# A change to a kernel

A Trainium2 kernel in Tile. Each change is traced through the code before it is run; then its result is given, and at the end why.

## The reference

~~~python
import jax, jax.numpy as jnp
from jax import lax
import numpy as np
D_MODEL = 1024
BATCH = 1
SEQ = 1024
DEPTH = 1
SB_HEADS = 8
SB_HEAD_DIM = 64
SB_WIDTH = SB_HEADS * SB_HEAD_DIM
Q_BLOCK = 128
CONV_GROUPS = 8
CONV_GROUP_DIM = 64
CONV_WIDTH = CONV_GROUPS * CONV_GROUP_DIM
CONV_KSIZE = 3
N_BRANCHES = 2
N_GROUPS = 4
EXPERTS_PER_GROUP = 8
N_EXPERTS = N_GROUPS * EXPERTS_PER_GROUP
TOP_K_IN_GROUP = 2
D_EXPERT = 256
NORM_EPS = 1e-6
IN_SIZES = (SB_WIDTH, SB_WIDTH, SB_WIDTH, CONV_WIDTH, CONV_WIDTH, CONV_WIDTH, D_MODEL, D_MODEL)
IN_PROJ_WIDTH = sum(IN_SIZES)
IN_SPLITS = tuple(int(s) for s in np.cumsum(IN_SIZES)[:-1])
kernel_name = "hybrid_stickbreak_shortconv_hmoe"
def rms_norm(x, g):
    xf = x.astype(jnp.float32)
    y = xf * lax.rsqrt(jnp.mean(xf * xf, axis=-1, keepdims=True) + NORM_EPS)
    return (y * g.astype(jnp.float32)).astype(x.dtype)
def stick_breaking_attention(q, k, v):
    B, H, S, dh = q.shape
    n_blocks = S // Q_BLOCK
    scale = SB_HEAD_DIM ** -0.5
    kf = k.astype(jnp.float32)
    vf = v.astype(jnp.float32)
    key_pos = jnp.arange(S)
    def one_block(i):
        start = i * Q_BLOCK
        qb = lax.dynamic_slice_in_dim(q, start, Q_BLOCK, axis=2).astype(jnp.float32)
        z = jnp.einsum('bhqd,bhkd->bhqk', qb, kf) * scale
        q_pos = start + jnp.arange(Q_BLOCK)
        mask = key_pos[None, :] < q_pos[:, None]
        neg_log_1m_beta = jnp.where(mask, jax.nn.softplus(z), 0.0)
        tail = lax.cumsum(neg_log_1m_beta, axis=3, reverse=True) - neg_log_1m_beta
        a = jnp.where(mask, jnp.exp(jax.nn.log_sigmoid(z) - tail), 0.0)
        return jnp.einsum('bhqk,bhkd->bhqd', a, vf)
    out = lax.map(one_block, jnp.arange(n_blocks))
    out = jnp.transpose(out, (1, 0, 3, 2, 4)).reshape(B, S, H * dh)
    return out.astype(q.dtype)
def short_conv_mixer(b_gate, c_gate, u, conv_w):
    S = u.shape[1]
    cu = c_gate * u
    cu_pad = jnp.pad(cu, ((0, 0), (CONV_KSIZE - 1, 0), (0, 0)))
    y = conv_w[0] * cu_pad[:, 0:S]
    for j in range(1, CONV_KSIZE):
        y = y + conv_w[j] * cu_pad[:, j:j + S]
    return b_gate * y
def hierarchical_moe(h, w_rg, b_rg, w_re, b_re, w_gate, w_up, w_down):
    N = h.shape[0]
    hf = h.astype(jnp.float32)
    g_logits = hf @ w_rg.astype(jnp.float32) + b_rg.astype(jnp.float32)
    g_prob = jax.nn.softmax(g_logits, axis=-1)
    _, g_idx = lax.top_k(g_logits, 1)
    g_w = jnp.take_along_axis(g_prob, g_idx, axis=-1)
    e_logits = (hf @ w_re.astype(jnp.float32) + b_re.astype(jnp.float32)).reshape(N, N_GROUPS, EXPERTS_PER_GROUP)
    e_in_group = jnp.take_along_axis(e_logits, g_idx[:, :, None], axis=1)[:, 0]
    top_v, top_i = lax.top_k(e_in_group, TOP_K_IN_GROUP)
    top_w = jax.nn.softmax(top_v, axis=-1)
    within = jnp.sum(jax.nn.one_hot(top_i, EXPERTS_PER_GROUP, dtype=jnp.float32) * top_w[..., None], axis=1)
    combine = (jax.nn.one_hot(g_idx[:, 0], N_GROUPS, dtype=jnp.float32)[:, :, None]
               * within[:, None, :] * g_w[:, :, None]).astype(h.dtype)
    y = jnp.zeros_like(h)
    for g in range(N_GROUPS):
        sl = slice(g * EXPERTS_PER_GROUP, (g + 1) * EXPERTS_PER_GROUP)
        act = jax.nn.silu(jnp.einsum('nd,edf->nef', h, w_gate[sl])) * jnp.einsum('nd,edf->nef', h, w_up[sl])
        act = act * combine[:, g, :, None]
        y = y + jnp.einsum('nef,efd->nd', act, w_down[sl])
    return y
def setup_inputs(seed: int = 0) -> dict:
    key = jax.random.key(seed)
    ks = jax.random.split(key, 20)
    f32 = jnp.float32
    nrm = lambda k, shape, fan_in: jax.random.normal(k, shape, f32) * (fan_in ** -0.5)
    gain = lambda k, shape: 1.0 + 0.05 * jax.random.normal(k, shape, f32)
    return {
        "x": jax.random.normal(ks[0], (BATCH, SEQ, D_MODEL), f32),
        "norm_mix_g": gain(ks[1], (DEPTH, D_MODEL)),
        "w_in": nrm(ks[2], (DEPTH, D_MODEL, IN_PROJ_WIDTH), D_MODEL),
        "q_norm_g": gain(ks[3], (DEPTH, SB_HEAD_DIM)),
        "k_norm_g": gain(ks[4], (DEPTH, SB_HEAD_DIM)),
        "conv_w": nrm(ks[5], (DEPTH, CONV_KSIZE, CONV_WIDTH), CONV_KSIZE),
        "w_sb_branch": nrm(ks[6], (DEPTH, SB_WIDTH, D_MODEL), SB_WIDTH),
        "w_conv_branch": nrm(ks[7], (DEPTH, CONV_WIDTH, D_MODEL), CONV_WIDTH),
        "w_out": nrm(ks[8], (DEPTH, D_MODEL, D_MODEL), D_MODEL),
        "norm_ffn_g": gain(ks[9], (DEPTH, D_MODEL)),
        "w_router_group": nrm(ks[10], (DEPTH, D_MODEL, N_GROUPS), D_MODEL),
        "b_router_group": 0.01 * jax.random.normal(ks[11], (DEPTH, N_GROUPS), f32),
        "w_router_expert": nrm(ks[12], (DEPTH, D_MODEL, N_EXPERTS), D_MODEL),
        "b_router_expert": 0.01 * jax.random.normal(ks[13], (DEPTH, N_EXPERTS), f32),
        "w_gate_e": nrm(ks[14], (DEPTH, N_EXPERTS, D_MODEL, D_EXPERT), D_MODEL),
        "w_up_e": nrm(ks[15], (DEPTH, N_EXPERTS, D_MODEL, D_EXPERT), D_MODEL),
        "w_down_e": nrm(ks[16], (DEPTH, N_EXPERTS, D_EXPERT, D_MODEL), D_EXPERT),
    }
def reference(x, norm_mix_g, w_in, q_norm_g, k_norm_g, conv_w, w_sb_branch, w_conv_branch,
              w_out, norm_ffn_g, w_router_group, b_router_group, w_router_expert,
              b_router_expert, w_gate_e, w_up_e, w_down_e):
    B, S, D = x.shape
    for l in range(DEPTH):
        h = rms_norm(x, norm_mix_g[l])
        proj = h @ w_in[l]
        q, k, v, c_b, c_c, c_u, g_a, g_b = jnp.split(proj, IN_SPLITS, axis=-1)
        q = rms_norm(q.reshape(B, S, SB_HEADS, SB_HEAD_DIM), q_norm_g[l]).transpose(0, 2, 1, 3)
        k = rms_norm(k.reshape(B, S, SB_HEADS, SB_HEAD_DIM), k_norm_g[l]).transpose(0, 2, 1, 3)
        v = v.reshape(B, S, SB_HEADS, SB_HEAD_DIM).transpose(0, 2, 1, 3)
        branch_a = stick_breaking_attention(q, k, v) @ w_sb_branch[l]
        branch_b = short_conv_mixer(c_b, c_c, c_u, conv_w[l]) @ w_conv_branch[l]
        merged = jax.nn.sigmoid(g_a) * branch_a + jax.nn.sigmoid(g_b) * branch_b
        x = x + merged @ w_out[l]
        h2 = rms_norm(x, norm_ffn_g[l]).reshape(B * S, D)
        y = hierarchical_moe(h2, w_router_group[l], b_router_group[l], w_router_expert[l],
                             b_router_expert[l], w_gate_e[l], w_up_e[l], w_down_e[l])
        x = x + y.reshape(B, S, D)
    return x
_drawn_inputs = setup_inputs
def setup_inputs(seed=0):
    import zlib
    import numpy as np
    out = dict(_drawn_inputs(seed))
    spreads = {}
    factors = {'q_norm_g': 2.741, 'k_norm_g': 3.267, 'b_router_group': 4.12, 'b_router_expert': 3.675}
    for name, (base, spread) in spreads.items():
        noise = np.random.default_rng([zlib.crc32(name.encode()), seed]).standard_normal(out[name].shape)
        drawn = base * np.exp(spread * noise) if base else spread * noise
        out[name] = __import__('jax').numpy.asarray(drawn.astype(out[name].dtype))
    for name, factor in factors.items():
        out[name] = (out[name] * factor).astype(out[name].dtype)
    return out
~~~

## The kernel

This version passes the check below. Parts that the changes do not touch are left out, as marked.

~~~python
from contextlib import ExitStack
import concourse.bass as bass
import concourse.tile as tile
from concourse import mybir
from concourse._compat import with_exitstack
import concourse._compat as _compat
def _warn_once_fixed(msg, *args, **kwargs):
    pass
_compat.warn_once_per_call_stack = _warn_once_fixed
_compat.log.warn_once_per_call_stack = _warn_once_fixed
try:
    bass.log.warn_once_per_call_stack = _warn_once_fixed
except Exception:
    pass
F32 = mybir.dt.float32
F32R = mybir.dt.float32r
BF16 = mybir.dt.bfloat16
I32 = mybir.dt.int32
AF = mybir.ActivationFunctionType
OP = mybir.AluOpType
AX = mybir.AxisListType
D = 1024
N = 1024
NH = 8
DH = 64
NE = 32
DE = 256
EPS = 1e-6
SLOTS = 96
NEG = -1.0e30
# ... lines 31 to 37 left out
):
    nc = tc.nc
    V, S, G, T, Y = nc.vector, nc.scalar, nc.gpsimd, nc.tensor, nc.sync
    ctx.enter_context(tc.manual_schedule())
    def pool(name, side="left", bufs=1, space=None):
        kw = dict(space=space) if space is not None else dict(reuse_waits="tile")
        return tc.alloc_tile_pool(name=name, bufs=bufs, side=side, **kw)
    consts = pool("consts")
    psum = pool("psum", space=bass.MemoryType.PSUM)
    dram = pool("dram", space=bass.MemoryType.DRAM)
    PS = psum.tile([128, 8, 512], F32, name="PS")
    h2d = dram.tile([N, D], F32, name="h2d")
    x2 = x.rearrange("b n d -> (b n) d")
    win = w_in[0]
    def mm(o, a, b, start, stop):
        T.matmul(o, a, b, start=start, stop=stop)
    def mm3(o, aH, aL, bH, bL, start, stop):
        mm(o, aH, bH, start, False)
        mm(o, aH, bL, False, False)
        mm(o, aL, bH, False, stop)
    def bcast_row(ap, n):
        return bass.AP(tensor=ap.tensor, offset=ap.offset, ap=[[0, 128], [1, n]])
    wp = pool("wp")
    WH = wp.tile([128, 3072], F32R, name="WH")
    WL = wp.tile([128, 3072], F32R, name="WL")
# ... lines 63 to 66 left out
    VT0 = vtp.tile([128, 8, 2, 128], F32R, name="vt0")
    hTp = pool("hT")
    hH = hTp.tile([128, 8, N], F32R, name="hH")
    hL = hTp.tile([128, 8, N], F32R, name="hL")
    xp = pool("xp", side="right")
    XT = [xp.tile([128, D], F32, name=f"x{t}") for t in range(8)]
    XN = [xp.tile([128, D], F32, name=f"xn{t}") for t in range(2)]
    xsq = xp.tile([128, D], F32, name="xsq")
    rows = consts.tile([28, 128], F32, name="rows")
    gq = consts.tile([128, 2, DH], F32, name="gq")
    Y.dma_start(XT[0], x2[0:128, :])
    Y.dma_start(rows[0:8], norm_mix_g[0].rearrange("(k p) -> k p", p=128))
    Y.dma_start(rows[8:20], conv_w[0].rearrange("j (b c) -> (j b) c", c=128))
    Y.dma_start(rows[20:28], norm_ffn_g[0].rearrange("(k p) -> k p", p=128))
    jp = xp.tile([128, 256], F32, name="jp")
    G.iota(jp, pattern=[[1, 256]], base=0, channel_multiplier=-1, allow_small_or_imprecise_dtypes=True)
    identF = consts.tile([128, 128], F32, name="identF")
    V.tensor_scalar(identF, jp[:, 0:128], 0.0, None, op0=OP.is_equal)
    cols = consts.tile([128, 28], F32, name="cols")
    T.transpose(PS[:, 7, 0:28], rows, identF[0:28, 0:28])
    V.tensor_copy(cols, PS[:, 7, 0:28])
    g1 = cols[:, 0:8]
    identR = consts.tile([128, 128], F32R, name="identR")
    identB = consts.tile([128, 128], BF16, name="identB")
    maskB = consts.tile([128, 256], BF16, name="maskB")
    beforeB = consts.tile([128, 128], BF16, name="beforeB")
    onesB = consts.tile([128, 128], BF16, name="onesB")
    gqk = consts.tile([128, DH], F32, name="gqk")
    def more_consts():
        V.tensor_copy(identR, identF)
        V.tensor_copy(identB, identF)
        V.tensor_scalar(maskB, jp, 0.0, NEG, op0=OP.is_ge, op1=OP.mult)
        V.tensor_scalar(beforeB, jp[:, 0:128], 0.0, None, op0=OP.is_gt)
        V.memset(onesB, 1.0)
        V.scalar_tensor_tensor(gqk, gq[:, 0], DH ** -0.5, gq[:, 1], op0=OP.mult, op1=OP.mult)
    def cw(j, b):
        return cols[:, 8 + 4 * j + b:9 + 4 * j + b]
    nrA = consts.tile([128, 16], F32, name="nrA")
    nrM = consts.tile([128, 16], F32, name="nrM")
    def rsqrt(y, ss, n, count, V=V):
        m, a = nrM[:, :n], nrA[:, :n]
        V.tensor_scalar(m, ss, 1.0 / count, EPS, op0=OP.mult, op1=OP.add)
        V.tensor_scalar(y.bitcast(I32), m.bitcast(I32), -0.5, float(0x5F3759DF), op0=OP.mult, op1=OP.add)
        for _ in range(3):
            V.tensor_mul(a, y, y)
            if V is G:
                V.tensor_mul(a, a, m)
                V.tensor_scalar(a, a, -0.5, 1.5, op0=OP.mult, op1=OP.add)
                V.tensor_mul(y, a, y)
            else:
                V.scalar_tensor_tensor(a, a, -0.5, m, op0=OP.mult, op1=OP.mult)
                V.scalar_tensor_tensor(y, a, 1.5, y, op0=OP.add, op1=OP.mult)
    WR = {}
    def w3_load(idx, kk, v=None):
        base, i = (0, idx) if idx < 4 else (1536, idx - 4)
        v = brp.tile([128, 1024], F32, name="br")[:, 0:768] if v is None else v
        v = v.rearrange("p (k j c) -> p k j c", k=2, j=3)
        for a in range(2):
            k = 2 * kk + a
            src = win[k * 128:(k + 1) * 128, base:base + 1536].rearrange("p (j c) -> p j c", j=3)
            Y.dma_start(v[:, a], src[:, :, i * 128:(i + 1) * 128])
        WR[idx, kk] = v
    def w3_split(idx, k):
        r = WR[idx, k // 2][:, k % 2]
        S.activation(WH3[:, k], r, AF.Copy, scale=g1[:, k:k + 1])
        V.scalar_tensor_tensor(WL3[:, k], r, g1[:, k:k + 1], WH3[:, k], op0=OP.mult, op1=OP.subtract)
        if idx and k in (1, 3):
            w3_load(idx, k // 2 + 2)
    xss = xp.tile([128, 8], F32, name="xss")
    xrs = xp.tile([128, 8], F32, name="xrs")
    def norm1s(t):
        S.activation(xsq, XT[t], AF.Square, accum_out=xss[:, t:t + 1])
        rsqrt(xrs[:, t:t + 1], xss[:, t:t + 1], 1, D, V if t == 0 else G)
    def norm1x(t):
        V.tensor_scalar(XN[t % 2], XT[t], xrs[:, t:t + 1], None, op0=OP.mult)
    def norm1b(t, n=1):
        xn = XN[t % 2]
        pb = PS[:, 2 * (t % 2):2 * (t % 2) + 2, :].rearrange("p b (k c) -> p (b k) c", c=128)
        tsl = slice(t * 128, (t + 1) * 128)
        for i in range(n):
            ks = slice(8 // n * i, 8 // n * (i + 1))
            for k in range(8 // n * i, 8 // n * (i + 1)):
                T.transpose(pb[:, k], xn[:, k * 128:(k + 1) * 128], identF)
            S.activation(hH[:, ks, tsl], pb[:, ks], AF.Copy)
            V.tensor_sub(hL[:, ks, tsl], pb[:, ks], hH[:, ks, tsl])
    FN1, FN2 = 4, 2
    LAG = 2
    PREP = [(0, 4, 6), (2, 8, 10), (8, 13, 16), (16, 20, 23), (24, 28, 31), (31, 36, 39), (41, 46, 49), (56, 61, 63)]
    ep = pool("ep")
    raw = ep.tile([128, 8, 256], F32, name="raw")
    qsq = ep.tile([128, 2, 256], F32, name="qsq")
    qss = ep.tile([128, 8, 4], F32, name="qss")
    qrs = ep.tile([128, 8, 4], F32, name="qrs")
    SETS = [ep.tile([128, 3, N], F32R, name=f"set{i}") for i in range(2)]
    VT = [VT0, ep.tile([128, 8, 2, 128], F32R, name="vt1")]
    ST = [ep.tile([128, 2, 384], F32R, name=f"st{i}") for i in range(2)]
    class Fill:
        def __init__(self):
            self.q, self.post, self.debt, self.slot = [], [], 0.0, 0
        def run(self, cost):
            self.debt += cost
            self.slot += 1
            while self.debt > 0:
                held = set()
                for i, (fn, c, blocked, kind) in enumerate(self.q):
                    if kind not in held:
                        if not blocked():
                            break
                        held.add(kind)
                    if len(held) == 2:
                        i = len(self.q)
                        break
                else:
                    i = len(self.q)
                if i == len(self.q):
                    self.debt = 0.0
                    return
                del self.q[i]
                fn()
                self.debt -= c
        def flush(self):
            todo, self.post = self.post, []
            for f in todo:
                f()
        def until(self, cond):
            while not cond():
                self.flush()
                if not cond():
                    self.run(max(0.01, 0.01 - self.debt))
    fill = Fill()
    busy = {}
    staged, wready = {}, {}
    prepped, scored, done = set(), set(), set()
    def early(since, lag):
        return since is None or fill.slot < since + lag
    def never():
        return False
    def w3_next(p, k):
        w3_split(p, k)
        wready[p, k] = fill.slot
    def qkv_mm(p, t, k, b):
        o = PS[:, b, 0:384]
        tsl = slice(t * 128, (t + 1) * 128)
        mm3(o, hH[:, k, tsl], hL[:, k, tsl], WH[:, k * 384:(k + 1) * 384],
            WL[:, k * 384:(k + 1) * 384], k == 0, k == 7)
        if t == 6 and k < 2:
            w3_load(p + 1, k)
        if t == 7:
            fill.post.append(lambda: w3_next(p + 1, k))
        if k == 7:
            busy[b] = None
            fill.post.append(lambda: qkv_out(p, t, b))
    def qkv_out(p, t, b):
        vt = VT[p % 2]
        done.add((p, t))
        o = PS[:, b, 0:384]
        busy[b] = fill.slot
        if p:
            assert (2 * p - 2, t // 2) in staged and (2 * p - 1, t // 2) in staged
        S.activation(raw[:, t], o[:, 0:256], AF.Copy)
        S.activation(qsq[:, t % 2], o[:, 0:256], AF.Square)
        pv = o[:, 256:384].rearrange("p (h d) -> p h d", h=2)
        vf = vt[:, t].rearrange("p h d -> p (h d)")
        vh = bass.AP(tensor=vf.tensor, offset=vf.offset, ap=[vf.ap[0], [192, 2], [1, 64]])
        vl = bass.AP(tensor=vf.tensor, offset=vf.offset + 64, ap=[vf.ap[0], [64, 2], [1, 64]])
        S.activation(vh, pv, AF.Copy)
        V.tensor_sub(vl, pv, vh)
        V.tensor_reduce(qss[:, t], qsq[:, t % 2].rearrange("p (g d) -> p g d", d=64), axis=AX.X, op=OP.add)
        if t % 2 == 1:
            h2_ = slice(t - 1, t + 1)
            rs = qrs[:, h2_].rearrange("p t g -> p (t g)")
            rsqrt(rs, qss[:, h2_].rearrange("p t g -> p (t g)"), 8, DH, G)
            rv = raw[:, h2_].rearrange("p t (g d) -> p (t g) d", d=64)
            G.tensor_mul(rv, rv, rs[:, :, None].to_broadcast([128, 8, 64]))
            for a in range(2):
                qv = raw[:, t - 1 + a, 0:128].rearrange("p (g d) -> p g d", d=64)
                G.tensor_mul(qv, qv, gqk[:, None, :].to_broadcast([128, 2, 64]))
    def prep_stage(h, bt):
        c = 64 * (h % 2)
        t0 = 2 * bt
        st = ST[bt % 2]
        staged[h, bt] = fill.slot
        qn = raw[:, t0:t0 + 2, c:c + 64]
        S.activation(st[:, :, 0:64], qn, AF.Copy)
        V.tensor_sub(st[:, :, 64:128], qn, st[:, :, 0:64])
        kn = raw[:, t0:t0 + 2, 128 + c:192 + c][:, :, None, :].to_broadcast([128, 2, 2, 64])
        kh = st[:, :, 128:256].rearrange("p t (u d) -> p t u d", u=2)
        kl = st[:, :, 256:384].rearrange("p t (u d) -> p t u d", u=2)
        S.activation(kh, kn, AF.Copy)
        V.tensor_sub(kl, kn, kh)
    def prep_tr(h, bt, a):
        st = ST[bt % 2]
        pb = PS[:, 7, 0:384].rearrange("p (j c) -> p j c", j=3)
        for j in range(3):
            T.transpose(pb[:, j].bitcast(F32R), st[:, a, j * 128:(j + 1) * 128], identR)
        busy[7] = None
        fill.post.append(lambda: prep_out(h, bt, a))
    def prep_out(h, bt, a):
        assert h < 2 or h - 2 in scored
        pb = PS[:, 7, 0:384].rearrange("p (j c) -> p j c", j=3)
        tsl = slice((2 * bt + a) * 128, (2 * bt + a + 1) * 128)
        S.activation(SETS[h % 2][:, :, tsl], pb, AF.Copy)
        busy[7] = fill.slot
        if a == 1:
            prepped.add((h, bt))
    def stream(p, main):
        ev = {}
        def prep_at(h, bt, i0, i1, i2):
            if 0 <= h < NH:
                ev.setdefault(i0, []).append((lambda: fill.post.append(lambda: prep_stage(h, bt)), 0.0, never, 1))
                for i, a in ((i1, 0), (i2, 1)):
                    ev.setdefault(i, []).append((lambda a=a: prep_tr(h, bt, a), 0.16,
                                                 lambda: early(busy.get(7, 0), LAG) or early(staged.get((h, bt)), LAG), 1))
        prep_at(2 * p, 3, *PREP[0])
        for bt in range(4):
            prep_at(2 * p + 1, bt, *PREP[1 + bt])
        for bt in range(3):
            prep_at(2 * p + 2, bt, *PREP[5 + bt])
        i = 0
        for it in main:
            yield from ev.pop(i, [])
            yield it
            i += 1
        for i in sorted(ev):
            yield from ev[i]
    def qkv_items(p, banks):
        for t in range(8):
            b = banks[t % len(banks)]
            for k in range(8):
                yield (lambda t=t, k=k, b=b: qkv_mm(p, t, k, b), 0.49,
                       lambda t=t, k=k, b=b: (k == 0 and early(busy.get(b, 0), 1) or t == 0 and p and early(wready.get((p, k)), 1)
                                              or p and k == 7 and not {(2 * p - 2, t // 2), (2 * p - 1, t // 2)} <= set(staged)), 0)
    def conv_items(banks):
        for n, (j, half) in enumerate((j, half) for j in (1, 2, 0) for half in range(2)):
            b = banks[n % len(banks)]
            for k in range(8):
                yield (lambda j=j, half=half, b=b, k=k: conv_mm(j, half, b, k), 0.65,
                       lambda n=n, b=b, k=k: (k == 0 and early(busy.get(b, 0), 1) or n == 0 and early(wready.get((4, k)), 1)
                                              or k == 7 and (NH - 1, min(n, 3)) not in staged), 0)
    def conv_mm(j, half, b, k):
        hs = slice(half * 512, (half + 1) * 512)
        mm3(PS[:, b, :], WH3[:, k, j, :], WL3[:, k, j, :], hH[:, k, hs], hL[:, k, hs], k == 0, k == 7)
        if k == 7:
            busy[b] = None
            fill.post.append(lambda: conv_out(j, half, b))
    def conv_out(j, half, b):
        hs = slice(half * 512, (half + 1) * 512)
        ps = PS[:, b, :]
        busy[b] = fill.slot
        rf = raw.rearrange("p t c -> p (t c)")
        cc, cu = rf[:, 0:N], rf[:, N:2 * N]
        vf = VT0.rearrange("p t h d -> p (t h d)")
        if j == 1:
            S.activation(cc[:, hs], ps, AF.Copy)
        elif j == 2:
            V.tensor_mul(cu[:, hs], cc[:, hs], ps)
            if half:
                conv_taps(V, cc, cu, 0)
        else:
            V.tensor_mul(cc[:, hs], cc[:, hs], ps)
            S.activation(vf[:, hs], cc[:, hs], AF.Copy)
            V.tensor_sub(vf[:, N + half * 512:N + (half + 1) * 512], cc[:, hs], vf[:, hs])
    def conv_taps(E, y, cu, b):
        E.tensor_scalar(y, cu, cw(2, b), None, op0=OP.mult)
        E.scalar_tensor_tensor(y[:, 1:N], cu[:, 0:N - 1], cw(1, b), y[:, 1:N], op0=OP.mult, op1=OP.add)
        E.scalar_tensor_tensor(y[:, 2:N], cu[:, 0:N - 2], cw(0, b), y[:, 2:N], op0=OP.mult, op1=OP.add)
    def att_units(h):
        us = []
        for i in range(4):
            w = [256, 512, 256, 512][i]
            cm = 1 if i >= 2 else 0
            for c in range(cm, -1, -1):
                us.append((h, i, c, w if c == cm else 512, c == cm))
        return us
    state = {"sp": 0, "n": 0}
    def s1(n, u):
        h, i, c, w, diag = u
        st = SETS[h % 2]
        z = PS[:, 0:2, 0:w]
        for j in range(2):
            t = 2 * i + j
            zj = z[:, j]
            qs = st[:, 0, t * 128:(t + 1) * 128]
            for v in range(2):
                mm(zj, qs, st[:, 1 + v, 512 * c:512 * c + w], v == 0, v == 1 and not diag)
            if diag:
                if j == 0:
                    mm(zj[:, w - 256:w], identB, maskB, False, True)
                else:
                    mm(zj[:, w - 128:w], identB, maskB[:, 0:128], False, True)
        if (i, c) == (3, 0):
            scored.add(h)
        P, B = PT[n % 2], BT[n % 3]
        S.activation(P[:, :, 0:w], z, AF.Sigmoid, scale=-1.0)
        S.activation(B[:, :, 0:w], z, AF.Sigmoid)
    def s2_scan(n, u):
        h, i, c, w, diag = u
        P = PT[n % 2]
        if diag:
            V.memset(P[:, :, w:w + 1], 1.0)
        for j in range(2):
            pr = P[:, j, 0:w][:, ::-1]
            V.tensor_tensor_scan(pr, pr, pr, 1.0 if diag else P[:, j, w:w + 1], op0=OP.mult, op1=OP.bypass)
        if c:
            V.tensor_copy(PT[(n + 1) % 2][:, :, 512:513], P[:, :, 0:1])
    def s2_mul(n, u):
        w = u[3]
        P, B = PT[n % 2], BT[n % 3]
        V.tensor_mul(B[:, :, 0:w], B[:, :, 0:w], P[:, :, 1:w + 1])
    def s3(n, u, nxt, nxt2, budget):
        h, i, c, w, diag = u
        B = BT[n % 3]
        vt = VT[(h // 2) % 2]
        av = PS[:, 6, 0:256]
        hl = []
        for sp in range(w // 256):
            tr = 4 + state["sp"] % 2
            ahl = AHL[state["sp"] % 3]
            state["sp"] += 1
            for sj in range(2):
                for j in range(2):
                    T.transpose(PS[:, tr, (sj * 2 + j) * 128:(sj * 2 + j + 1) * 128],
                                B[:, j, (sp * 2 + sj) * 128:(sp * 2 + sj + 1) * 128], identF)
            S.activation(ahl[:, 0], PS[:, tr], AF.Copy)
            hl.append((tr, ahl))
        tr, ahl = hl[0]
        V.tensor_sub(ahl[:, 1], PS[:, tr], ahl[:, 0])
        fill.run(budget / 3)
        if nxt2:
            s1(n + 2, nxt2)
        if nxt:
            s2_scan(n + 1, nxt)
        for tr, ahl in hl[1:]:
            V.tensor_sub(ahl[:, 1], PS[:, tr], ahl[:, 0])
        if nxt:
            s2_mul(n + 1, nxt)
        fill.flush()
        fill.run(budget / 3)
        for sp, (tr, ahl) in enumerate(hl):
            for sj in range(2):
                s = 4 * c + 2 * sp + sj
                for v in range(2):
                    mm(av, vt[:, s, h % 2, :], ahl[:, v, sj * 256:(sj + 1) * 256],
                       diag and sp == 0 and sj == 0 and v == 0,
                       c == 0 and sp == w // 256 - 1 and sj == 1 and v == 1)
        if c == 0:
            m = slice(64 * (h % 2), 64 * (h % 2) + 64)
            o = slice(64 - 64 * (h % 2), 128 - 64 * (h % 2))
            S.activation(AVT[m], av[o], AF.Copy)
            V.tensor_add(attF[m, h // 2, i * 256:(i + 1) * 256], av[m], AVT[m])
        fill.flush()
        fill.run(budget / 3)
    def load_x1(t):
        Y.dma_start(XT[t], x2[t * 128:(t + 1) * 128, :])
    rawf = raw.rearrange("p t c -> p (t c)")
    w3_load(0, 0)
    w3_load(0, 1)
    load_x1(1)
    w3_load(0, 2, rawf[:, 0:768])
    w3_load(0, 3, rawf[:, 768:1536])
    load_x1(2)
    for a, g in enumerate((q_norm_g, k_norm_g)):
        Y.dma_start(gq[:, a], bcast_row(g, DH))
    for t in range(3, 8):
        load_x1(t)
    norm1s(0)
    norm1x(0)
    for k in range(4):
        w3_split(0, k)
    norm1s(1)
    norm1b(0, 2)
    for k in range(4, 8):
        w3_split(0, k)
    norm1s(2)
    fill.q += stream(-1, qkv_items(0, [4, 5, 6]))
    def fill_n(n):
        n = len(fill.q) - n
        while len(fill.q) > n:
            fill.run(max(0.01, 0.01 - fill.debt))
    norm1x(1)
    for t in range(8):
        fill_n(4 if t == 0 else 2)
        if t + 1 < 8:
            norm1b(t + 1)
        if t + 3 < 8:
            norm1s(t + 3)
        if t == 0:
            more_consts()
        fill_n(4)
        if t + 2 < 8:
            norm1x(t + 2)
        if t < 7:
            fill.until(lambda: (0, t) in done)
    xp.release()
    attp = pool("attF", side="right")
    attF = attp.tile([128, 4, N], F32, name="attF")
    ap = pool("ap")
    PT = [ap.tile([128, 2, 516], F32, name=f"pt{i}") for i in range(2)]
    BT = [ap.tile([128, 2, 512], F32, name=f"bt{i}") for i in range(3)]
    AHL = [ap.tile([128, 2, 512], F32R, name=f"ahl{i}") for i in range(3)]
    AVT = ap.tile([128, 256], F32, name="avt")
    UN = []
    for h in range(NH):
        UN += att_units(h)
    cost = {256: 0.55, 512: 1.0}
    per_pair = 2 * sum(cost[u[3]] for u in att_units(0))
    FILL = 40.0
    def unit(n):
        return UN[n] if n < len(UN) else None
    fill.q += stream(0, qkv_items(1, [2, 3]))
    fill.until(lambda: {(0, 0), (0, 1)} <= prepped)
    s1(0, UN[0])
    s1(1, UN[1])
    fill.flush()
    fill_n(FN1)
    s2_scan(0, UN[0])
    s2_mul(0, UN[0])
    fill.flush()
    fill_n(FN2)
    for n, u in enumerate(UN):
        h = u[0]
        if n and h % 2 == 0 and UN[n - 1][0] != h:
            p = h // 2
            fill.q += stream(p, qkv_items(p + 1, [2, 3]) if p < 3 else conv_items([2, 3]))
        nx2 = unit(n + 2)
        if nx2:
            fill.until(lambda: all((nx2[0], bt) in prepped for bt in range(nx2[1] + 1)))
        s3(n, u, unit(n + 1), nx2, FILL * cost[u[3]] / per_pair)
    fill.until(lambda: not fill.q and not fill.post)
    ap.release()
    ep.release()
    hTq = hTp
    hlp = pool("hlp")
    aH = hlp.tile([128, 4, N], F32R, name="aH")
    aL = hlp.tile([128, 4, N], F32R, name="aL")
    c3 = hlp.tile([128, 2, 3, N], F32R, name="c3")
    v0 = VT0.rearrange("p t h d -> p (t h d)")
    cH = [v0[:, 0:N]] + [c3[:, 0, b] for b in range(3)]
    cL = [v0[:, N:2 * N]] + [c3[:, 1, b] for b in range(3)]
    class Job:
        pass
    jobs = []
    def job(src, nk, gain, mH, mL, post):
        j = Job()
        j.src, j.nk, j.gain, j.mH, j.mL, j.post = src, nk, gain, mH, mL, post
        j.slot = len(jobs) % 3
        jobs.append(j)
    def job_load(j):
        nk = j.nk
        rt = brp.tile([128, 1024], F32, name="br")
        r = rt.rearrange("p (k c) -> p k c", c=128)
        Y.dma_start(r[:, 0:nk], j.src.rearrange("(k p) c -> p k c", p=128))
        j.wH = WH[:, j.slot * 1024:(j.slot + 1) * 1024].rearrange("p (k c) -> p k c", c=128)
        j.wL = WL[:, j.slot * 1024:(j.slot + 1) * 1024].rearrange("p (k c) -> p k c", c=128)
        if j.gain:
            for k in range(nk):
                S.activation(j.wH[:, k], r[:, k], AF.Copy, scale=g1[:, k:k + 1])
                V.scalar_tensor_tensor(j.wL[:, k], r[:, k], g1[:, k:k + 1], j.wH[:, k],
                                       op0=OP.mult, op1=OP.subtract)
        else:
            S.activation(j.wH[:, 0:nk], r[:, 0:nk], AF.Copy)
            V.tensor_sub(j.wL[:, 0:nk], r[:, 0:nk], j.wH[:, 0:nk])
    def job_mm(j, pair):
        for k in range(j.nk):
            seq = ((j.wH, j.mH), (j.wH, j.mL), (j.wL, j.mH))
            for q, (w, m) in enumerate(seq):
                for half in range(2):
                    mm(PS[:, 2 * pair + half, :], w[:, k], m[k][:, half * 512:(half + 1) * 512],
                       k == 0 and q == 0, k == j.nk - 1 and q == 2)
        j.post(PS[:, 2 * pair:2 * pair + 2, :].rearrange("p b c -> p (b c)"))
    hHk = [hH[:, k] for k in range(8)]
    hLk = [hL[:, k] for k in range(8)]
    aHk = [aH[:, k] for k in range(4)]
    aLk = [aL[:, k] for k in range(4)]
    cp = pool("cp", bufs=2)
    cst = {}
    def conv_jobs(b):
        def post_c(ps):
            cst["cc"] = cp.tile([128, N], F32, name="cc")
            S.activation(cst["cc"], ps, AF.Copy)
        def post_u(ps):
            cu = cp.tile([128, N], F32, name="cu")
            V.tensor_mul(cu, cst["cc"], ps)
            conv_taps(V, cst["cc"], cu, b)
        def post_b(ps):
            y = cst["cc"]
            V.tensor_mul(y, y, ps)
            S.activation(cH[b], y, AF.Copy)
            V.tensor_sub(cL[b], y, cH[b])
        for base, post in ((2048, post_c), (2560, post_u), (1536, post_b)):
            c0 = base + b * 128
            job(win[:, c0:c0 + 128], 8, True, hHk, hLk, post)
    mst = {}
    mjobs = []
    def merge_jobs(b):
        blk = slice(b * 128, (b + 1) * 128)
        def post_gb(ps):
            S.activation(mst["mg"][:, :, b, :], ps.rearrange("p (t c) -> p t c", c=128), AF.Sigmoid)
        def post_bb(ps):
            mg = mst["mg"][:, :, b, :]
            V.tensor_mul(mg, mg, ps.rearrange("p (t c) -> p t c", c=128))
        def post_ga(ps):
            mst[b] = mst["mp"].tile([128, N], F32, name="sga")
            S.activation(mst[b], ps, AF.Sigmoid)
        def post_ba(ps):
            V.tensor_mul(mst[b], mst[b], ps)
            mg = mst["mg"][:, :, b, :]
            (G if b < 6 else V).tensor_add(mg, mg, mst[b].rearrange("p (t c) -> p t c", c=128))
# ... lines 575 to 595 left out
    OW = {}
    hHf = hH.rearrange("p k n -> p (k n)")
    hLf = hL.rearrange("p k n -> p (k n)")
    MHL = [hLf[:, i * 2048:(i + 1) * 2048].rearrange("p (v b c) -> p v b c", v=2, b=8) for i in (1, 2)]
    MHL.append(VT0.rearrange("p t h d -> p (t h d)").rearrange("p (v b c) -> p v b c", v=2, b=8))
    def out_w(k):
        r = brp.tile([128, 1024], F32, name="br")
        Y.dma_start(r, w_out[0][k * 128:(k + 1) * 128, :])
        if k < 3:
            sl = slice(1024 * ((len(jobs) + k) % 3), 1024 * ((len(jobs) + k) % 3) + 1024)
            OW[k] = (WH[:, sl], WL[:, sl])
        else:
            v = hHf[:, (k - 3) * 2048:(k - 2) * 2048] if k < 7 else hLf[:, 0:2048]
            OW[k] = (v[:, 0:1024], v[:, 1024:2048])
        S.activation(OW[k][0], r, AF.Copy)
        V.tensor_sub(OW[k][1], r, OW[k][0])
    def merged_hl(t, b0=0, b1=8):
        m = MHL[t % 3]
        S.activation(m[:, 0, b0:b1], MG[:, t, b0:b1], AF.Copy)
        V.tensor_sub(m[:, 1, b0:b1], MG[:, t, b0:b1], m[:, 0, b0:b1])
    NCJ = 9
    for n, j in enumerate(jobs):
        if n == NCJ:
            cp.release()
            mgp = pool("mgp", side="right")
            MG = mgp.tile([128, 8, 8, 128], F32, name="mg")
            mst["mg"] = MG
            mst["mp"] = pool("mp", side="right", bufs=2)
        left = len(jobs) - n
        if left > 2:
            job_load(jobs[n + 2])
# ... lines 627 to 637 left out
        elif left == 1:
            out_w(1)
            for t in range(2):
                merged_hl(t, 6, 7)
        job_mm(j, (n - len(jobs)) % 4)
    OUT_K = (3, 4, 5, 6, 0, 1, 2, 7)
    for t in range(2):
# ... lines 645 to 649 left out
    OHA = rc.tile([128, NE], F32, name="oha")
    OHB = rc.tile([128, NE], BF16, name="ohb")
    RK = rc.tile([128, 16], F32, name="rk")
    GE = rc.tile([128, 16], F32, name="ge")
    iot = rc.tile([128, 128], F32, name="iot")
    G.iota(iot, pattern=[[1, 128]], base=0, channel_multiplier=0, allow_small_or_imprecise_dtypes=True)
    iog = rc.tile([128, 4, 8], F32, name="iog")
    G.iota(iog, pattern=[[1, 4], [0, 8]], base=0, channel_multiplier=0, allow_small_or_imprecise_dtypes=True)
    tok = rc.tile([128, 8], F32, name="tok")
    G.iota(tok, pattern=[[128, 8]], base=1, channel_multiplier=1, allow_small_or_imprecise_dtypes=True)
    dumpc = rc.tile([128, 1], F32, name="dumpc")
    G.iota(dumpc, pattern=[[0, 1]], base=N + 1, channel_multiplier=1, allow_small_or_imprecise_dtypes=True)
    idx = rc.tile([128, NE], I32, name="idx")
    slw = rc.tile([128, 2, NE], F32, name="slw")
    wsl, rsl = slw[:, 0], slw[:, 1]
    TW = rc.tile([128, 16, 3], F32, name="TW")
    incl = rc.tile([128, NE], F32, name="incl")
    nxi = rc.tile([1, 1], I32, name="nxi")
# ... lines 668 to 674 left out
    CH = []
    lst = {"n": 0}
    def load_chunk(r, i, wg, wu, wd, Y=Y):
        if i < 4:
            v = r.rearrange("p (k j c) -> p k j c", k=2, j=2)
            for j, w in enumerate((wg, wu)):
                Y.dma_start(v[:, :, j], w[i * 256:(i + 1) * 256].rearrange("(k p) c -> p k c", p=128))
        else:
            Y.dma_start(r, wd[(i - 4) * 128:(i - 3) * 128])
    def load_upto(n, ring=0, Y=Y):
        while lst["n"] < min(n, len(chunks)):
            e, i = chunks[lst["n"]]
            load_chunk(CH[lst["n"] % (ring or len(chunks))], i, w_gate_e[0, e], w_up_e[0, e], w_down_e[0, e], Y)
            lst["n"] += 1
    NCA, NCB, NPRE = 6, 13, 4
    NC = NCA + 14 + NCB
    cha = pool("cha", side="right")
    CH += [cha.tile([128, 1024], F32, name=f"cha{i}") for i in range(NCA)]
    xop = pool("xop", side="right")
    XR = [xop.tile([128, D], F32, name=f"xr{i}") for i in range(4)]
    HX = [xop.tile([128, D], F32, name=f"hx{i}") for i in range(2)]
    X1T = xop.tile([128, 8, 128], F32, name="x1t")
    g2 = xop.tile([128, D], F32, name="g2")
    op = pool("op", side="right")
    sqj = op.tile([128, D], BF16, name="sqj")
    n2s = op.tile([128, 16], F32, name="n2s")
    n2r = op.tile([128, 8], F32, name="n2r")
    wr = op.tile([128, 8, 36], F32, name="wrt")
    rb = op.tile([128, 36], F32, name="rb")
    LG = [op.tile([128, 40], F32, name=f"lg{i}") for i in range(2)]
    def load_x(t):
        Y.dma_start(XR[t % 4], x2[t * 128:(t + 1) * 128, :])
# ... lines 707 to 721 left out
    def out_mm(t, k, halves=(0, 1)):
        m, (wh, wl) = MHL[t % 3], OW[k]
        for half in halves:
            hs = slice(half * 512, (half + 1) * 512)
            mm3(PS[:, 2 * (t % 2) + half, :], m[:, 0, k], m[:, 1, k], wh[:, hs], wl[:, hs],
                k == OUT_K[0], k == OUT_K[-1])
    sm = pool("sm", side="right", bufs=2)
    RNK = PS[:, 6, 64:96]
    TAB = PS[0:SLOTS, 7, 0:NE]
    TABW = PS[0:SLOTS, 5, 0:2 * NE]
    pb = PS[:, 4, :].rearrange("p (k c) -> p k c", c=128)
    st = {}
    def add_x(t, half):
        hs = slice(half * 512, (half + 1) * 512)
        xr = XR[t % 4][:, hs]
        V.tensor_add(xr, xr, PS[:, 2 * (t % 2) + half, :])
        S.activation(sqj[:, hs], xr, AF.Square, accum_out=n2s[:, 2 * t + half:2 * t + half + 1])
    def put_x(t, half):
        tsl, hs = slice(t * 128, (t + 1) * 128), slice(half * 512, (half + 1) * 512)
        G.tensor_mul(HX[t % 2][:, hs], XR[t % 4][:, hs], g2[:, hs])
        Y.dma_start(h2d[tsl, hs], HX[t % 2][:, hs])
        Y.dma_start(out[tsl, hs], XR[t % 4][:, hs])
    def norm2(t, E):
        ss = n2s[:, 2 * t:2 * t + 1]
        E.tensor_add(ss, ss, n2s[:, 2 * t + 1:2 * t + 2])
        rsqrt(n2r[:, t:t + 1], ss, 1, D, E)
    def tr_x(t, half):
        xr = XR[t % 4]
        for k in range(4):
            kk = 4 * half + k
            T.transpose(pb[:, k], xr[:, kk * 128:(kk + 1) * 128], identF)
        S.activation(X1T[:, 4 * half:4 * half + 4], pb, AF.Copy)
    def route(t):
# ... lines 755 to 760 left out
        m8 = sm.tile([128, 2, 8], F32, name="m8")
        i8 = sm.tile([128, 2, 8], mybir.dt.uint32, name="i8")
        s = sm.tile([128, 12], F32, name="s")
        pen = sm.tile([128, NE], F32, name="pen")
        OH = sm.tile([128, 2, NE], F32, name="OH")
        ohs = sm.tile([128, NE], BF16, name="ohs")
        tw = sm.tile([128, 2, 3, NE], F32, name="tw")
# ... lines 768 to 795 left out
    def rank(t):
# ... lines 797 to 802 left out
        R = sm.tile([128, 2, SLOTS], F32, name="R")
        pr = sm.tile([128, 2, NE], F32, name="pr")
# ... lines 805 to 812 left out
    def table(t):
        R, tw = st.pop(t)
        for c in range(2):
            i = 2 * t + c
            mm(TAB, R[:, c], tw[:, c, 0], i == 0, i == 15)
        for c in range(2):
            i = 2 * t + c
            mm(TABW, R[:, c], tw[:, c, 1:3].rearrange("p a e -> p (a e)"), i == 0, i == 15)
# ... lines 821 to 823 left out
    CH += [brp.tile([128, 1024], F32, name="br") for _ in range(2)]
# ... lines 825 to 827 left out
    def sched(t, n):
        for f, a in EV.get((t, n), ()):
            f(*a)
    EV = {}
    def at(t, n, f, *a):
        EV.setdefault((t, n), []).append((f, a))
    def stages(t, a, b, c, d, e):
        at(*a, tr_x, t, 0)
        at(*b, tr_x, t, 1)
        at(*c, route, t)
        at(*d, rank, t)
        at(*e, table, t)
# ... lines 840 to 844 left out
    def finish(t):
        for half in range(2):
            add_x(t, half)
        norm2(t, G)
        for half in range(2):
            put_x(t, half)
# ... lines 851 to 866 left out
    for half in range(2):
        for n, k in enumerate(OUT_K):
            out_mm(t, k, (half,))
            if n % 2:
                sched(t, 4 * half + n // 2)
            if half and n == 1:
                tr_x(7, 0)
        add_x(7, half)
# ... lines 875 to 881 left out
    t2 = sm.tile([128, NE], F32, name="t2")
# ... lines 883 to 885 left out
    ext = rc.tile([128, NE], F32, name="ext")
    cnt = rc.tile([128, NE], F32, name="cnt")
    def count_slots():
        mm(RNK, onesB, OHB, True, True)
        V.tensor_copy(cnt, RNK)
        V.memset(ext, 0.0)
        for r in range(1, (N - 1) // SLOTS + 1):
            V.scalar_tensor_tensor(ext, cnt, float(SLOTS * r), ext, op0=OP.is_gt, op1=OP.add)
        V.tensor_tensor_scan(incl, ext, ext, 0.0, op0=OP.add, op1=OP.bypass)
        V.tensor_copy(nxi, incl[0:1, NE - 1:NE])
# ... lines 896 to 899 left out
    XE = [XR[i][0:SLOTS] for i in range(3)]
    XET = [me.tile([128, 2, 8, SLOTS], F32R, name=f"xet{i}") for i in range(2)]
    YE = [XR[3][0:SLOTS], me.tile([SLOTS, D], F32, name="ye")]
    SG = [me.tile([SLOTS, DE], F32, name="sg")] * 2
    AC = [me.tile([SLOTS, DE], F32, name=f"ac{i}") for i in range(2)]
    ACT_ = [me.tile([128, 2, 2, SLOTS], F32R, name=f"act{i}") for i in range(2)]
    HW = [(WH[:, i * 1024:(i + 1) * 1024], WL[:, i * 1024:(i + 1) * 1024]) for i in range(3)]
# ... lines 907 to 909 left out
    CH += [chb.tile([128, 1024], F32, name=f"chb{i}") for i in range(NCB)]
    load_upto(NCA + 14 + NPRE, NC)
    gate = dram.tile([1, 16], F32, name="gate")
    def gather(e):
        G.indirect_dma_start(out=XE[e % 3][:, :], out_offset=None, in_=h2d[:, :],
                             in_offset=bass.IndirectOffsetOnAxis(ap=idx[0:SLOTS, e:e + 1], axis=0),
                             bounds_check=N - 1, oob_is_err=False)
    split = {}
    cst2 = {"n": 0, "h": 0}
    def split_chunk(r, key):
        wh, wl = HW[cst2["h"] % len(HW)]
        cst2["h"] += 1
        S.activation(wh, r, AF.Copy)
        V.tensor_sub(wl, r, wh)
        split[key] = (wh, wl)
    def split_upto(n):
        while cst2["n"] < min(n, len(chunks)):
            e, i = chunks[cst2["n"]]
            split_chunk(CH[cst2["n"] % NC], (e, i))
            cst2["n"] += 1
            load_upto(cst2["n"] + NC, NC)
    def expert_mm(e, i, xt, at, o):
        wh, wl = split.pop((e, i))
        if i < 4:
            for kk in range(2):
                k = 2 * i + kk
                cs = slice(kk * 512, (kk + 1) * 512)
                mm3(o, xt[:, 0, k], xt[:, 1, k], wh[:, cs], wl[:, cs], k == 0, k == 7)
        else:
            k = i - 4
            for half in range(2):
                hs = slice(half * 512, (half + 1) * 512)
                mm3(PS[0:SLOTS, 2 + half, :], at[:, 0, k], at[:, 1, k], wh[:, hs], wl[:, hs], k == 0, k == 1)
    def xT(e):
        xe = XE[e % 3]
        xt = XET[e % 2]
        for half in range(2):
            pb = PS[:, 4 + half, 0:4 * SLOTS].rearrange("p (k c) -> p k c", c=SLOTS)
            for k in range(4):
                kk = half * 4 + k
                T.transpose(pb[:, k], xe[:, kk * 128:(kk + 1) * 128], identF[0:SLOTS, 0:SLOTS])
            S.activation(xt[:, 0, half * 4:half * 4 + 4], pb, AF.Copy)
            V.tensor_sub(xt[:, 1, half * 4:half * 4 + 4], pb, xt[:, 0, half * 4:half * 4 + 4])
    pos = {"n": 0}
    def gateup(e):
        xt = XET[e % 2]
        o = PS[0:SLOTS, e % 2, :]
        for i in range(4):
            expert_mm(e, i, xt, None, o)
            pos["n"] += 1
            split_upto(pos["n"] + 3)
        sg, ac = SG[e % 2], AC[e % 2]
        S.activation(sg, o[:, 0:DE], AF.Silu, scale=rsl[0:SLOTS, e:e + 1])
        V.scalar_tensor_tensor(ac, o[:, DE:2 * DE], wsl[0:SLOTS, e:e + 1], sg, op0=OP.mult, op1=OP.mult)
    def aT(e):
        ac, at = AC[e % 2], ACT_[e % 2]
        pb = PS[:, 6, 0:2 * SLOTS].rearrange("p (k c) -> p k c", c=SLOTS)
        for k in range(2):
            T.transpose(pb[:, k], ac[:, k * 128:(k + 1) * 128], identF[0:SLOTS, 0:SLOTS])
        S.activation(at[:, 0], pb, AF.Copy)
        V.tensor_sub(at[:, 1], pb, at[:, 0])
    def down(e):
        at, ye = ACT_[e % 2], YE[e % 2]
        for k in range(2):
            expert_mm(e, 4 + k, None, at, None)
            pos["n"] += 1
            split_upto(pos["n"] + 3)
        S.activation(ye, PS[0:SLOTS, 2:4, :].rearrange("p b c -> p (b c)"), AF.Copy)
        G.indirect_dma_start(out=out[:, :], out_offset=bass.IndirectOffsetOnAxis(ap=idx[0:SLOTS, e:e + 1], axis=0),
                             in_=ye[:, :], in_offset=None, compute_op=OP.add)
# ... lines 980 to 998 left out
    ROT = [lp.tile([128, SLOTS], F32, name=f"ro{i}") for i in range(2)]
    cj = lp.tile([128, 1], F32, name="cj")
    le = lp.tile([128, 2, NE], F32, name="le")
    es = lp.tile([128, 4], F32, name="es")
    ei = lp.tile([1, 1], I32, name="ei")
    rr = lp.tile([128, 2, 16], F32, name="rr")
    ix = lp.tile([128, 1], I32, name="ix")
    wx = lp.tile([128, 5], F32, name="wx")
# ... lines 1007 to 1049 left out
_INS = ['x', 'norm_mix_g', 'w_in', 'q_norm_g', 'k_norm_g', 'conv_w', 'w_sb_branch', 'w_conv_branch',
        'w_out', 'norm_ffn_g', 'w_router_group', 'b_router_group', 'w_router_expert', 'b_router_expert',
        'w_gate_e', 'w_up_e', 'w_down_e']
def kernel(**inputs):
# ... lines 1054 to 1060 left out
    for name in _INS:
        a = _np.ascontiguousarray(inputs[name])
        arrays[f"in_{name}_dram"] = a
        args.append(nc.dram_tensor(f"in_{name}_dram", a.shape, _mybir.dt.from_np(a.dtype), kind="ExternalInput").ap())
    args.append(nc.dram_tensor("out_0_dram", (N + 128, D), _mybir.dt.float32, kind="ExternalOutput").ap())
    with _tile.TileContext(nc) as tc:
        tile_hybrid_block(tc, *args)
    r = _run(nc, [arrays], core_ids=[0])
    return r.results[0]["out_0_dram"][:N].reshape(1, N, D)
~~~

## The check

Each version is built for the chip and then run in the instruction-level simulator with its race detector on. The run must end, and the outputs must be finite and agree with the reference within bounds. A version can fail by a data race, a semaphore race, a deadlock, NaN or inf, wrong values, a read of memory that it has not written, or a refusal by the build. The simulator fills memory that was never written with NaN and refuses most reads of bytes that still belong to an earlier tile. Tile gives a tile its slot at its first write; tiles of one tag take their slots in the order in which the code first writes them, while other ready work may be reordered; a deadlock over slots is found when the kernel is built.

## Change 1, to the kernel above

~~~diff
--- before.py
+++ after.py
@@ -149,8 +149,9 @@
                 T.transpose(pb[:, k], xn[:, k * 128:(k + 1) * 128], identF)
             S.activation(hH[:, ks, tsl], pb[:, ks], AF.Copy)
             V.tensor_sub(hL[:, ks, tsl], pb[:, ks], hH[:, ks, tsl])
+        fill.clk += 0.86
     FN1, FN2 = 4, 2
-    LAG = 2
+    LAG = (2,3,.5,.5)
     PREP = [(0, 4, 6), (2, 8, 10), (8, 13, 16), (16, 20, 23), (24, 28, 31), (31, 36, 39), (41, 46, 49), (56, 61, 63)]
     ep = pool("ep")
     raw = ep.tile([128, 8, 256], F32, name="raw")
@@ -162,10 +163,9 @@
     ST = [ep.tile([128, 2, 384], F32R, name=f"st{i}") for i in range(2)]
     class Fill:
         def __init__(self):
-            self.q, self.post, self.debt, self.slot = [], [], 0.0, 0
+            self.q, self.post, self.debt, self.clk = [], [], 0.0, 0.0
         def run(self, cost):
             self.debt += cost
-            self.slot += 1
             while self.debt > 0:
                 held = set()
                 for i, (fn, c, blocked, kind) in enumerate(self.q):
@@ -184,6 +184,7 @@
                 del self.q[i]
                 fn()
                 self.debt -= c
+                self.clk += c
         def flush(self):
             todo, self.post = self.post, []
             for f in todo:
@@ -192,18 +193,21 @@
             while not cond():
                 self.flush()
                 if not cond():
+                    n = len(self.q)
                     self.run(max(0.01, 0.01 - self.debt))
+                    if len(self.q) == n:
+                        self.clk += 0.2
     fill = Fill()
     busy = {}
     staged, wready = {}, {}
     prepped, scored, done = set(), set(), set()
     def early(since, lag):
-        return since is None or fill.slot < since + lag
+        return since is None or fill.clk < since + lag
     def never():
         return False
     def w3_next(p, k):
         w3_split(p, k)
-        wready[p, k] = fill.slot
+        wready[p, k] = fill.clk
     def qkv_mm(p, t, k, b):
         o = PS[:, b, 0:384]
         tsl = slice(t * 128, (t + 1) * 128)
@@ -220,7 +224,7 @@
         vt = VT[p % 2]
         done.add((p, t))
         o = PS[:, b, 0:384]
-        busy[b] = fill.slot
+        busy[b] = fill.clk
         if p:
             assert (2 * p - 2, t // 2) in staged and (2 * p - 1, t // 2) in staged
         S.activation(raw[:, t], o[:, 0:256], AF.Copy)
@@ -245,7 +249,7 @@
         c = 64 * (h % 2)
         t0 = 2 * bt
         st = ST[bt % 2]
-        staged[h, bt] = fill.slot
+        staged[h, bt] = fill.clk
         qn = raw[:, t0:t0 + 2, c:c + 64]
         S.activation(st[:, :, 0:64], qn, AF.Copy)
         V.tensor_sub(st[:, :, 64:128], qn, st[:, :, 0:64])
@@ -266,7 +270,7 @@
         pb = PS[:, 7, 0:384].rearrange("p (j c) -> p j c", j=3)
         tsl = slice((2 * bt + a) * 128, (2 * bt + a + 1) * 128)
         S.activation(SETS[h % 2][:, :, tsl], pb, AF.Copy)
-        busy[7] = fill.slot
+        busy[7] = fill.clk
         if a == 1:
             prepped.add((h, bt))
     def stream(p, main):
@@ -276,7 +280,7 @@
                 ev.setdefault(i0, []).append((lambda: fill.post.append(lambda: prep_stage(h, bt)), 0.0, never, 1))
                 for i, a in ((i1, 0), (i2, 1)):
                     ev.setdefault(i, []).append((lambda a=a: prep_tr(h, bt, a), 0.16,
-                                                 lambda: early(busy.get(7, 0), LAG) or early(staged.get((h, bt)), LAG), 1))
+                                                 lambda: early(busy.get(7, 0), LAG[0]) or early(staged.get((h, bt)), LAG[1]), 1))
         prep_at(2 * p, 3, *PREP[0])
         for bt in range(4):
             prep_at(2 * p + 1, bt, *PREP[1 + bt])
@@ -294,14 +298,14 @@
             b = banks[t % len(banks)]
             for k in range(8):
                 yield (lambda t=t, k=k, b=b: qkv_mm(p, t, k, b), 0.49,
-                       lambda t=t, k=k, b=b: (k == 0 and early(busy.get(b, 0), 1) or t == 0 and p and early(wready.get((p, k)), 1)
+                       lambda t=t, k=k, b=b: (k == 0 and early(busy.get(b, 0), LAG[2]) or t == 0 and p and early(wready.get((p, k)), LAG[3])
                                               or p and k == 7 and not {(2 * p - 2, t // 2), (2 * p - 1, t // 2)} <= set(staged)), 0)
     def conv_items(banks):
         for n, (j, half) in enumerate((j, half) for j in (1, 2, 0) for half in range(2)):
             b = banks[n % len(banks)]
             for k in range(8):
                 yield (lambda j=j, half=half, b=b, k=k: conv_mm(j, half, b, k), 0.65,
-                       lambda n=n, b=b, k=k: (k == 0 and early(busy.get(b, 0), 1) or n == 0 and early(wready.get((4, k)), 1)
+                       lambda n=n, b=b, k=k: (k == 0 and early(busy.get(b, 0), LAG[2]) or n == 0 and early(wready.get((4, k)), LAG[3])
                                               or k == 7 and (NH - 1, min(n, 3)) not in staged), 0)
     def conv_mm(j, half, b, k):
         hs = slice(half * 512, (half + 1) * 512)
@@ -312,7 +316,7 @@
     def conv_out(j, half, b):
         hs = slice(half * 512, (half + 1) * 512)
         ps = PS[:, b, :]
-        busy[b] = fill.slot
+        busy[b] = fill.clk
         rf = raw.rearrange("p t c -> p (t c)")
         cc, cu = rf[:, 0:N], rf[:, N:2 * N]
         vf = VT0.rearrange("p t h d -> p (t h d)")
@@ -356,6 +360,7 @@
                     mm(zj[:, w - 128:w], identB, maskB[:, 0:128], False, True)
         if (i, c) == (3, 0):
             scored.add(h)
+        fill.clk += 0.85 * w / 512
         P, B = PT[n % 2], BT[n % 3]
         S.activation(P[:, :, 0:w], z, AF.Sigmoid, scale=-1.0)
         S.activation(B[:, :, 0:w], z, AF.Sigmoid)
@@ -389,6 +394,7 @@
                                 B[:, j, (sp * 2 + sj) * 128:(sp * 2 + sj + 1) * 128], identF)
             S.activation(ahl[:, 0], PS[:, tr], AF.Copy)
             hl.append((tr, ahl))
+            fill.clk += 0.43
         tr, ahl = hl[0]
         V.tensor_sub(ahl[:, 1], PS[:, tr], ahl[:, 0])
         fill.run(budget / 3)
@@ -409,6 +415,7 @@
                     mm(av, vt[:, s, h % 2, :], ahl[:, v, sj * 256:(sj + 1) * 256],
                        diag and sp == 0 and sj == 0 and v == 0,
                        c == 0 and sp == w // 256 - 1 and sj == 1 and v == 1)
+        fill.clk += 0.85 * w / 512
         if c == 0:
             m = slice(64 * (h % 2), 64 * (h % 2) + 64)
             o = slice(64 - 64 * (h % 2), 128 - 64 * (h % 2))
@@ -442,7 +449,11 @@
     def fill_n(n):
         n = len(fill.q) - n
         while len(fill.q) > n:
+            m = len(fill.q)
             fill.run(max(0.01, 0.01 - fill.debt))
+            if len(fill.q) == m:
+                fill.flush()
+                fill.clk += 0.2
     norm1x(1)
     for t in range(8):
         fill_n(4 if t == 0 else 2)
~~~

### Trace

**Step 1. Hunks in order.**
- `norm1b` adds `fill.clk += 0.86`; `LAG` becomes `(2,3,.5,.5)`.
- `Fill` replaces `slot` (one per `run`) by `clk` (issued cost).
- `until` adds 0.2 to `clk` when nothing issued.
- `early` compares `clk`; `wready`, `staged` and `busy` store it.
- `prep_tr` uses lags 2 (bank 7) and 3 (stage); qkv and conv items use 0.5.
- `s1` and `s3` add to `clk`.
- `fill_n` flushes and adds 0.2 when stuck.

No tile, bank, shape or operand changes. Only the program order of existing work can move.

**Step 2. Names.** `norm1b` and `s1` use `fill` as a closure and assign only an attribute; both are first called after `fill = Fill()`. The printed lines leave no `fill.slot`, and all printed uses of `LAG` are indexed. Closed.

**Step 3. What depends on order.** Tile derives the waits from the written order, so an order is wrong if a reader is written before its producer, or a writer before the last reader. The guards:
- bank reuse: `busy[b] = None` until `qkv_out`, `conv_out` or `prep_out`;
- weights: `wready`;
- `raw` overwrite: the `k == 7` test on `staged`, plus an assert;
- `SETS`: `assert h < 2 or h - 2 in scored`.

`prep_stage` has no guard (`never`). It reads `raw[:, t0:t0 + 2]`, which `qkv_out` writes. `run` lets a kind 1 item overtake a blocked kind 0 item. Can the new clock let a stage overtake its own producers? Steps 4 to 6 test this.

**Step 4. Phase 0 by numbers.** `norm1b(0,2)` gives clk 0.86, so the first item on bank 4 passes `early(0, .5)`. Each `run` brings debt to 0.01, so it issues one costed item.
- t=0: four items reach 2.82, `norm1b(1)` 3.68, four more 5.64. `until` flushes `qkv_out(0,0)`; `busy[4] = 5.64`.
- t=1 ends at 10.42, t=2 at 15.20, on banks 5 and 6.
- t=3 returns to bank 4, freed about ten units earlier. Stage (0,0) sits before item 31, pops at zero cost with it, and is staged at 19.98, after `qkv_out(0,0)` and `(0,1)`.
- t=4: at 22.80 `prep_tr(0,0,0)` needs 22.98, so item 36 goes first (23.29), then the transpose (23.45).
- t=5: `prep_tr(0,0,1)` needs 25.45 and issues at 26.76. Stage (0,1) is flushed at 27.90; rows 2 and 3 are long written.
- t=6 ends at 34.80.
- t=7: items 56, 57, `prep_tr(0,1,1)`, stage (0,2), items 58, 59, ending at 36.92.

Kind 0 is never blocked here, so nothing overtakes. `fill_n` removes at most six queue entries per t and `until` stops once t is done, so no item of t+1 precedes `norm1b(t+1)`.

**Step 5. Entry to attention.** `until` flushes once: `w3_next(1,0..3)`, `prep_out(0,1,1)` and stage (0,2) run, and (0,0) and (0,1) are prepped. The two `s1` calls move clk to 38.195. `fill_n(FN1)`: item 60 at 38.685, 61, 62 at 39.665. `prep_tr(0,2,0)` waits for 39.92, so item 63 follows at 40.155, and the next flush runs `qkv_out(0,7)`.

Does a late item 63 collide with attention in bank 5? `s3(0)` has w=256 and uses `tr = 4` only; bank 5 comes with `s3(1)`. `qkv_out(0,7)` is already written before either. Closed by the `fill.flush()` after `s2_mul(0, UN[0])`.

**Step 6. A middle pair p.** Main items belong to pair p+1; kind 1 order is (2p,3), (2p+1,0..3), (2p+2,0..2).

Item 7 is held by `k == 7` until (2p+1,0) is staged. That stage is queued at index 8, so kind 1 must overtake; its rows belong to pair p and are complete. The same holds at items 23, 39 and 55 for bt 1 to 3.

Stage (2p+2,0), at index 31, is the dangerous one: it needs items 0 to 15 and their `qkv_out`. It stands behind both transposes of (2p+1,3), which need that block staged; from then on every `k == 7` test is satisfied. It could then overtake only on a busy bank. Between a bank's k=7 item and its next k=0 item lie eight items of the other bank, 3.92 units, while one `run` gets at most 3.92/3 = 1.31 before a flush. The old output is therefore flushed and its 0.5 lag has elapsed. Main goes first by queue position. Stages at 41 and 56 need items through 31 and 47, and the same argument holds.

Stage (2p+2,3) heads the next stream. Main may be held there by `wready`, but only on items of the following pair, so `qkv_mm(p+1,7,7)` has already posted `qkv_out`. `post` is first in, first out, so the stage reads written rows.

**Step 7. Asserts.** `prep_out(2p+2,0)` needs head 2p scored. From the pair start, five blocks at about 5.3 plus a lag of 3 put that transpose near 29. `s1` of unit (3,0) is issued in the head's fourth `s3`, near 3.4 + 6.5 + 3.9 + 2.2 = 16. Could an `until` push the chain past it? It stops once its own blocks are prepped, and blocks of head 2p+1 are first asked for after head 2p is scored. For `prep_out(2p+1,·)`, head 2p−1 was scored before the stream was appended. Both hold.

ST halves: a stage two blocks later follows all transposes of the earlier block in kind 1 order. VT: `prepped` implies `qkv_out` for those rows, and every `s1` precedes its `s3`.

**Step 8. Can a Python loop spin?** A None in `busy`, or an absent `wready` or `staged`, clears by a flush; a lag clears by 0.2 per stuck pass. `until` flushes first and `fill_n` now flushes when stuck. The `k == 7` holds wait on kind 1, which then moves. With an empty queue, `run` returns and posts drain. The tail `until(lambda: not fill.q and not fill.post)` therefore ends.

**Step 9. Last pair and loads.** Conv items wait for (7, min(n,3)) before `conv_out` overwrites those rows of `raw`; n=0 to 3 write rows 0–1, 2–3, 4–5 and 6–7, which matches. `VT0` is rewritten in pair 3, after the last `s3` of heads 4 and 5. `w3_load` is still issued in main order (t=6, then the splits at k=1 and k=3), so the `br` tiles keep their order. The allocation of `brp` is left out, but its sequence does not move.

PSUM banks remain apart: 0–1 scores, 2–3 qkv or conv, 4–5 transposes, 6 values, 7 prep. The Trainium skill says that a second `first_mm` in an open bank and quadrant clears the first group's bits; no printed path opens two groups in one bank.

**Step 10. Weighing.** The change reorders existing work under unchanged data guards. The riskiest access is the read of `raw` in the unguarded `prep_stage`; it is closed by queue position, by the `k == 7` hold and by the FIFO `post`. Residual risk is a clock interleaving in an untraced pair that trips an assert at build. The forecast is a pass.

Verdict before the run: it passes the check (chance of passing: 92 in 100).

### Result

The version passed the check.

## Why change 1 passed

A near version gave wrong values:

~~~text
output 0 (1, 1024, 1024): relative error 6.461e-02 (under 2e-2 is asked for); farthest at (0, 173, 656): -0.3463181257247925 for 1.2685378789901733
~~~

From that version to this one:

~~~diff
--- before.py
+++ after.py
@@ -152,5 +152,5 @@
         fill.clk += 0.86
     FN1, FN2 = 4, 2
-    LAG = (3,4,1.5,1.5)
+    LAG = (2,3,.5,.5)
     PREP = [(0, 4, 6), (2, 8, 10), (8, 13, 16), (16, 20, 23), (24, 28, 31), (31, 36, 39), (41, 46, 49), (56, 61, 63)]
     ep = pool("ep")
@@ -482,5 +482,5 @@
     cost = {256: 0.55, 512: 1.0}
     per_pair = 2 * sum(cost[u[3]] for u in att_units(0))
-    FILL = 44.0
+    FILL = 40.0
     def unit(n):
         return UN[n] if n < len(UN) else None
~~~

The easiest place to break is the very first item. `prep_stage` carries `never`, so nothing tests that `qkv_out` has written `raw`; only queue order protects it. `run` lets a kind 1 item pass a blocked kind 0 item, and the `k == 7` hold is off for p = 0 (`or p and k == 7`).

At the first `fill_n`, `fill.clk` is 0.86, from `norm1b(0, 2)`. Bank 4 has no entry in `busy`, so the test is `early(0, LAG[2])`. With 0.5 it is open: main items run, and stage (0,0) waits for index 31. The line that keeps the order is `LAG = (2,3,.5,.5)`.

With 1.5 in the near version, 0.86 < 1.5 blocks item 0. Stage (0,0) is popped at zero cost, the next stuck pass flushes it, and main starts only at 1.66. `prep_stage(0, 0)` then reads `raw` rows 0 and 1 while they hold `w3_load(0, 2, rawf[:, 0:768])`: finite weights, written bytes, properly ordered. Head 0 gets wrong q and k for tokens 0 to 255, which fits wrong values without NaN or race; row 173 lies in that range. The message names no access, so the tie is by derivation. `FILL` is first used later.

The rule comes from the code.

On a chip. No chip run of this version is shown, and a pass in the simulator leaves that open.

The trace in hindsight. The forecast was right. Step 4 decided it with "the first item on bank 4 passes `early(0, .5)`", which is the line that separates the two versions, though the trace did not mark its 0.86 against 0.5 as the margin.

Step 10 is incomplete in "it is closed by queue position, by the `k == 7` hold": in phase 0 that hold is off since p is 0, and queue position holds only while item 0 is unblocked.

Step 6 is false in "one `run` gets at most 3.92/3 = 1.31 before a flush": the third run of one `s3` and the first of the next have no flush between them unless `until` has to wait, so 2.61 can be issued. Even with one item of overshoot that stays under 3.92, so its conclusion stands.

Step 6 is also false in "That stage is queued at index 8, so kind 1 must overtake": `PREP[1]` is `(2, 8, 10)`, so stage (2p+1,0) is queued at index 2, and the stages for bt 1 to 3 at 8, 16 and 24. Each stands ahead of the item that it releases (7, 23, 39 and 55), so these holds need no overtaking by position.

Step 4 is false in "removes at most six queue entries per t": at t=0 `fill_n(4)` runs twice and removes eight. These are exactly the items of t=0, so the conclusion stands.

The result settles the doubt about an assert in untraced pairs. Step 9 leaned on the unprinted `brp` allocation.

To carry over. When a scheduling clock or lag changes in a queue where one kind may overtake a blocked other kind, test the first item's gate at the starting clock, and check whether any unguarded item behind it would then read its buffer before the producer is issued.
